# A change to a kernel

A Trainium2 kernel in raw Bass. Each change is traced through the code before it is run; then its result is given, and at the end why.

## The inputs

From the reference program:

~~~python
D_MODEL = 1024
BATCH = 1
SEQ = 512
DEPTH = 1
LRU_WIDTH = 512
LRU_BLOCKS = 8
LRU_BLOCK_DIM = LRU_WIDTH // LRU_BLOCKS
LRU_CONV = 4
LRU_C = 8.0
N_HEADS = 8
HEAD_DIM = 64
ATT_WIDTH = N_HEADS * HEAD_DIM
MIX_WIDTH = LRU_WIDTH + ATT_WIDTH
IN_WIDTH = 2 * LRU_WIDTH + 3 * ATT_WIDTH
MOBA_BLOCK = 256
MOBA_TOPK = 3
Q_CHUNK = 32
D_FF = 3072
FFN_CONV = 3
PLE_DIM = 256
EPS = 1e-6
NEG = -1e30
kernel_name = "hymba_rglru_moba_convffn_ple"
_drawn_inputs = setup_inputs
def setup_inputs(seed: int = 0) -> dict:
    key = jax.random.key(seed)
    ks = jax.random.split(key, 24)
    f32 = jnp.float32
    def nrm(k, shape, scale):
        return jax.random.normal(k, shape, f32) * scale
    def gain(k, shape):
        return 1.0 + 0.05 * jax.random.normal(k, shape, f32)
    u = jax.random.uniform(ks[9], (DEPTH, LRU_WIDTH), f32, 0.9, 0.999)
    a0 = u ** (1.0 / LRU_C)
    lru_lambda = jnp.log(a0) - jnp.log1p(-a0)
    return {
        "x": nrm(ks[0], (BATCH, SEQ, D_MODEL), 1.0),
        "p": nrm(ks[1], (DEPTH, BATCH, SEQ, PLE_DIM), 1.0),
        "ln_mix": gain(ks[2], (DEPTH, D_MODEL)),
        "w_in": nrm(ks[3], (DEPTH, D_MODEL, IN_WIDTH), D_MODEL ** -0.5),
        "conv_w": nrm(ks[4], (DEPTH, LRU_CONV, LRU_WIDTH), LRU_CONV ** -0.5),
        "conv_b": nrm(ks[5], (DEPTH, LRU_WIDTH), 0.01),
        "gate_a_w": nrm(ks[6], (DEPTH, LRU_BLOCKS, LRU_BLOCK_DIM, LRU_BLOCK_DIM), LRU_BLOCK_DIM ** -0.5),
        "gate_a_b": nrm(ks[7], (DEPTH, LRU_WIDTH), 0.01),
        "gate_x_w": nrm(ks[8], (DEPTH, LRU_BLOCKS, LRU_BLOCK_DIM, LRU_BLOCK_DIM), LRU_BLOCK_DIM ** -0.5),
        "gate_x_b": nrm(ks[10], (DEPTH, LRU_WIDTH), 0.01),
        "lru_lambda": lru_lambda,
        "q_gain": gain(ks[11], (DEPTH, HEAD_DIM)),
        "k_gain": gain(ks[12], (DEPTH, HEAD_DIM)),
        "w_out": nrm(ks[13], (DEPTH, MIX_WIDTH, D_MODEL), MIX_WIDTH ** -0.5),
        "ln_ffn": gain(ks[14], (DEPTH, D_MODEL)),
        "w_up": nrm(ks[15], (DEPTH, D_MODEL, 2 * D_FF), D_MODEL ** -0.5),
        "ffn_conv_w": nrm(ks[16], (DEPTH, FFN_CONV, D_FF), FFN_CONV ** -0.5),
        "ffn_conv_b": nrm(ks[17], (DEPTH, D_FF), 0.01),
        "w_down": nrm(ks[18], (DEPTH, D_FF, D_MODEL), D_FF ** -0.5),
        "ln_ple": gain(ks[19], (DEPTH, D_MODEL)),
        "w_ple_gate": nrm(ks[20], (DEPTH, D_MODEL, D_MODEL), D_MODEL ** -0.5),
        "w_ple_proj": nrm(ks[21], (DEPTH, PLE_DIM, D_MODEL), PLE_DIM ** -0.5),
    }
def setup_inputs(seed=0):
    import zlib
    import numpy as np
    out = dict(_drawn_inputs(seed))
    spreads = {}
    factors = {'gate_a_b': 64.0,
     'gate_x_b': 60.922,
     'q_gain': 6.474,
     'k_gain': 7.162,
     'ffn_conv_b': 8.0,
     'ln_ple': 7.356,
     'conv_b': 2.798}
    for name, (base, spread) in spreads.items():
        noise = np.random.default_rng([zlib.crc32(name.encode()), seed]).standard_normal(out[name].shape)
        drawn = base * np.exp(spread * noise) if base else spread * noise
        out[name] = __import__('jax').numpy.asarray(drawn.astype(out[name].dtype))
    for name, factor in factors.items():
        out[name] = (out[name] * factor).astype(out[name].dtype)
    return out
~~~

## The kernel

This version passes the check below. Parts that the changes do not touch are left out, as marked.

~~~python
from contextlib import ExitStack
import concourse.bass as bass
from concourse import mybir
F32 = mybir.dt.float32
F32R = mybir.dt.float32r
I32 = mybir.dt.int32
ALU = mybir.AluOpType
ACT = mybir.ActivationFunctionType
AX = mybir.AxisListType
P = 128
T = 512
TT = T // P
D = 1024
KD = D // P
LRU = 512
LT = LRU // P
HEADS = 8
DH = 64
PAIRS = HEADS // 2
FF = 3072
FT = FF // P
PLE = 256
EPS = 1e-6
NEG = -1e30
RING = 4
CW = 1024
KB = 1024
C_XL = 0
C_GL = C_XL + LT
C_Q = C_GL + LT
C_K = C_Q + 4
C_V = C_K + 4
C_OL = C_V + 4
C_OA = C_OL + 4
C_UP = C_OA + 4
PHASES = 3
PH_CHUNKS = 2 * FT // PHASES + KD
PH_PAIRS = FT // PHASES // 2
C_PP = C_UP + PHASES * PH_CHUNKS
C_PG = C_PP + 1
C_PQ = C_PG + KD
N_CHUNKS = C_PQ + 1
V_LN_MIX, V_CONV_W, V_CONV_B, V_BA, V_BX, V_LAM = 0, 8, 24, 28, 32, 40
V_LN_FFN, V_LN_PLE, V_QG, V_KG, NA = 44, 52, 60, 61, 62
V_FCW, V_FCB, NB = NA, NA + 3 * FT, 4 * FT
NV = NA + NB
def score_bank(st, b):
    return {4: 7, 5: 0, 6: 1}[b] if st == 1 else b
def score_tiles(st):
    e = st % 2
    o = 1 - e if st < 2 else e
    return [(h, i, score_bank(st, b), c0) for h, i, b, c0 in ((e, 3, 4, 0), (o, 2, 5, 0), (o, 1, 6, P if st < 2 else 2 * P), (e, 0, 6, 0))]
def score_order():
    halves = (((0, 6, 0), (3, 4, 0)), ((2, 5, 0), (1, 6, P)))
    order = []
    for half, tiles in enumerate(halves):
        start = 0
        for i, b, c0 in tiles:
            for term in range(3):
                order.append((start, half, term, i, b, c0))
                start += (i + 1) * P
    return [step[1:] for step in sorted(order)]
STEPS = 2 * PAIRS
V_ORDER = (0, 1, 2, 3)
TURNED = [(0, 0, 512, (0,)), (512, 1, 512, (1, 3)), (1024, 2, 256, (2,))]
PV_BANK = 7
TEND = 0
FILL_BANK = [2, 3, 7, 3, 3, 3, 3, 3]
OA_BANK = [3, 4, 5, 6, 0, 1, 2, 7]
S_OFF = {3: 0, 2: 512, 0: 896, 1: 1024}
PT_OFF = {0: 0, 1: 512, 3: 896, 2: 1024}
S_COLS = 1280
DOWN = [(0, 0), (1, 0), (0, 1), (1, 1), (2, 0), (2, 1), (3, 0), (3, 1)]
HALF = T // 2
B11, B22, T6, T7, T4, T3, T1 = range(7)
def up_chunk(f, half):
    return C_UP + f // 8 * PH_CHUNKS + f % 8 * 2 + half
def down_chunk(n):
    return C_UP + n // KD * PH_CHUNKS + 16 + n % KD
def down_index(c):
    ph, i = divmod(c - C_UP, PH_CHUNKS)
    return ph * KD + i - 16 if 0 <= ph < PHASES and i >= 16 else None
def whole_count(c):
    if c < C_UP:
        return c - (RING - 1)
    return c - (RING - 1) - KD * min((c - C_UP) // PH_CHUNKS, PHASES)
def slope(h):
    return 2.0 ** (-8.0 * (h + 1) / HEADS)
def build(nc, x, x_t, p_t, lead_in, weights, vectors, gates, out):
    with ExitStack() as ctx:
        arena = 203 * KB
        base = [nc.sbuf_base + 31 & ~31]
        def at(name, shape, offset, dt=F32):
            return nc.alloc_sbuf_tensor_at(name, shape, dt, offset=base[0] + offset)
        def sem(name):
            return ctx.enter_context(nc.semaphore(name))
        raw = [at(f"raw{s}", [P, CW], 4 * KB * s) for s in range(RING)]
        whi = [at(f"whi{s}", [P, CW], 4 * KB * (4 + s), F32R) for s in range(RING)]
        wlo = [at(f"wlo{s}", [P, CW], 4 * KB * (8 + s), F32R) for s in range(RING)]
        res = at("res", [P, KD, T], 48 * KB)
        uhi = at("uhi", [P, KD, T], 64 * KB, F32R)
        ulo = at("ulo", [P, KD, T], 80 * KB, F32R)
        BIG = 96 * KB
        xtok = at("xtok", [P, TT, D], BIG)
        lx = at("lx", [P, LT, T], BIG)
        lt = at("lt", [P, LT, T], BIG + 8 * KB)
        mixhi = at("mixhi", [P, KD, T], BIG + 16 * KB, F32R)
        mixlo = at("mixlo", [P, KD, T], BIG + 32 * KB, F32R)
        li = at("li", [P, LT, T], BIG + 24 * KB)
        lq = at("lq", [P, LT, T], BIG + 40 * KB)
        qk_tok = [at("qtok", [P, TT, T], BIG + 48 * KB), at("ktok", [P, TT, T], BIG + 56 * KB)]
        prob = [at(f"prob{i}", [P, S_COLS], BIG + off * KB) for i, off in enumerate((48, 53, 8, 68))]
# ... lines 113 to 133 left out
        TMP = 192 * KB
# ... lines 135 to 143 left out
        ident = at("ident", [P, P], C0)
        ones = at("ones", [P, P], C0 + 512)
        ones_r = at("ones_r", [P, P], C0 + 2560, F32R)
        vec = at("vec", [P, NV], C0 + 1024)
        sp4 = at("sp4", [P, LT], C0 + 1664)
        small = at("small", [P, 48], C0 + 1696)
        ssq = at("ssq", [P, 2, TT * HEADS], C0 + 1888)
        sm = at("sm", [P, 2, 20], C0 + 2400)
        qg4 = at("qg4", [P, PAIRS], C0 + 2272)
        diag_hi, diag_lo = at("diag_hi", [P, T], TMP + 6 * KB, F32R), at("diag_lo", [P, T], TMP + 4 * KB, F32R)
        acc_hi, acc_lo = at("acc_hi", [P, T], TMP, F32R), at("acc_lo", [P, T], TMP + 2 * KB, F32R)
        rstd_hi = at("rstd_hi", [P, TT], C0 + 1728, F32R)
        lead = at("lead", [P, KD + 2 * P], TMP + 6 * KB)
        wg = at("wg", [P, P], 211 * KB)
        junk = [at("junk0", [P, D], TMP + 2 * KB), at("junk1", [P, D], 207 * KB)]
        ptok = at("ptok", [P, 2, T], 207 * KB)
        pThi = at("pThi", [P, 2, T], 176 * KB, F32R)
        pTlo = at("pTlo", [P, 2, T], 181 * KB, F32R)
        ss1, rstd1 = (small[:, 4 * i:4 * i + 4] for i in range(2))
        rstd_lo = small[:, 12:16]
        z4, az4, e4, w4, s4, q4, h4 = (small[:, 16 + 4 * i:20 + 4 * i] for i in range(7))
        lam4 = vec[:, V_LAM:V_LAM + LT]
        spe4 = at("spe4", [P, LT], C0 + 2304)
        hb12 = at("hb12", [P, 3 * LT], C0 + 2336)
        assert C0 + 2560 + 512 <= 207 * KB and base[0] + 219 * KB <= nc.sbuf_usable_end
        def parts(st):
            return score_tiles(st)
        def parts_upto(st):
            return sum(len(parts(i)) for i in range(st))
        psum = ctx.enter_context(nc.psum_tensor("psum", [P, 8 * 512], F32))
        bank = [psum[:, 512 * i:512 * (i + 1)] for i in range(8)]
        cell = psum[:, :].rearrange("p (b w) -> p b w", w=HALF)
        SETS = ((0, 1, 3, 4), (5, 6, 7, 2))
        mbank = [bank[i] for i in (3, 4, 0, 1, 2, 5, 6, 7)]
        def up_bank(f, half):
            return mbank[4 * (f // 2 % 2) + 2 * (f % 2) + half]
        slab_in = [sem(f"slab_in{k}") for k in range(KD)]
        raw_in = [sem(f"raw_in{s}") for s in range(RING)]
        w_hi, w_lo = sem("w_hi"), sem("w_lo")
        chunk_done = sem("chunk_done")
        x_in = [sem(f"x_in{j}") for j in range(TT)]
        vec_in, gw_in, p_in = sem("vec_in"), sem("gw_in"), sem("p_in")
        half_in = [sem(f"half_in{k}") for k in range(KD + 1)]
        half_hi, half_lo, xl_done = sem("half_hi"), sem("half_lo"), sem("xl_done")
        wg_ok = sem("wg_ok")
        ident_ok, dist_ok, pool_step = sem("ident_ok"), sem("dist_ok"), sem("pool_step")
        sp_step, sp_ok = sem("sp_step"), sem("sp_ok")
        exp_lam, exp_ok_lru, row_sq = sem("exp_lam"), sem("exp_ok_lru"), sem("row_sq")
        u_hi, u_lo = sem("u_hi"), sem("u_lo")
        ss_step, ms_ok, std_ok, rstd_ok = sem("ss_step"), sem("ms_ok"), sem("std_ok"), sem("rstd_ok")
        ones_ok, rstd_split, acc_split = sem("ones_ok"), sem("rstd_split"), sem("acc_split")
        diag_ok, bc_done, rbc_ok = sem("diag_ok"), sem("bc_done"), sem("rbc_ok")
        lx_ok = sem("lx_ok")
        xs_ok, tap_ok, conv_step, gs_ok, gelu_ok = (sem(n) for n in ("xs_ok", "tap_ok", "conv_step", "gs_ok", "gelu_ok"))
        gw_hi, gw_lo, xc_hi, xc_lo = sem("gw_hi"), sem("gw_lo"), sem("xc_hi"), sem("xc_lo")
# ... lines 199 to 226 left out
        def _(sp):
            def load(c, s):
                if isinstance(c, int) and c < 2 * RING:
                    sp.wait_ge(half_lo, 2 * (c - RING) + 3)
                elif isinstance(c, int) and down_index(c - RING) is not None:
                    sp.wait_ge(d_lo, 2 * (down_index(c - RING) + 1))
                    sp.wait_ge(w_sum, 2 * (down_index(c - RING) + 1))
                elif isinstance(c, int):
                    sp.wait_ge(w_lo, whole_count(c - RING))
                else:
                    sp.wait_ge(w_lo, c - (2 * RING - 1))
                sp.dma_start(raw[s][:, :], weights[bass.ds(c * P, P), :]).then_inc(raw_in[s], 16)
            def load_slab(k):
                sp.dma_start(res[:, k, :], x_t[:, k, :]).then_inc(slab_in[k], 16)
            def load_x(j):
                sp.dma_start(xtok[:, j, :], x[j * P:(j + 1) * P, :]).then_inc(x_in[j], 16)
            def load_half(k):
                half_cols = slice((k % 2) * LRU, (k % 2 + 1) * LRU)
                sp.dma_start(raw[k // 2][:, half_cols], weights[(k // 2) * P:(k // 2 + 1) * P, half_cols]).then_inc(half_in[k], 16)
            load_slab(0)
            sp.dma_start(raw[0][:, 2 * P:LRU], weights[0:P, 2 * P:LRU]).then_inc(half_in[KD], 16)
            load_slab(1)
            load_half(1)
            load_slab(2)
            load_half(2)
            sp.dma_start(vec[:, :], vectors[:, :]).then_inc(vec_in, 16)
            load_slab(3)
            load_half(3)
            load_x(0)
            load_slab(4)
            load_half(4)
            load_slab(5)
            load_half(5)
# ... lines 260 to 266 left out
            load_x(3)
            sp.dma_start(gw[:, :, :], gates[:, :, :]).then_inc(gw_in, 16)
            for m in range(1, LT):
                load(C_GL + m, m)
# ... lines 271 to 288 left out
            def key_out(p):
                sp.wait_ge(qkT_lo, PAIRS + p + 1)
                for half in (upper, lower):
                    sp.dma_start(k_more[p][half, :, :].bitcast(F32), kT[p][lower, :, :].bitcast(F32)).then_inc(k_out[p - 1], 16)
            def key_twice(p):
                sp.wait_ge(k_out[p - 1], 32)
                sp.dma_start(kT[p][lower, :, :].bitcast(F32), kT[p][upper, :, :].bitcast(F32)).then_inc(k_two[p - 1], 16)
# ... lines 296 to 316 left out
        def _(pool):
            nc.gpsimd.memset(ones[:, :], 1.0).then_inc(ident_ok, 1)
            nc.gpsimd.memset(ident[:, :], 0.0).then_inc(pool_step, 1)
            pool.wait_ge(pool_step, 1)
            nc.gpsimd.affine_select(out=ident[:, :], in_=ident[:, :], compare_op=ALU.not_equal, fill=1.0, base=0,
                                    pattern=[[-1, P]], channel_multiplier=1).then_inc(ident_ok, 1)
            nc.gpsimd.iota(iota[:, :], pattern=[[1, T]], base=-(T - P), channel_multiplier=-1).then_inc(pool_step, 1)
            pool.wait_ge(pool_step, 2)
            nc.gpsimd.tensor_copy(dist[:, :], iota[:, :]).then_inc(pool_step, 1)
            pool.wait_ge(pool_step, 3)
            nc.gpsimd.affine_select(out=dist[:, :], in_=dist[:, :], compare_op=ALU.is_ge, fill=NEG, base=T - P,
                                    pattern=[[-1, T]], channel_multiplier=1).then_inc(dist_ok, 1)
            def lo_part(c, s):
                pool.wait_ge(w_hi, whole_count(c) if isinstance(c, int) else c - (RING - 1))
                nc.gpsimd.tensor_tensor(wlo[s][:, 0:CW // 2], raw[s][:, 0:CW // 2], whi[s][:, 0:CW // 2].bitcast(F32), ALU.subtract)
                nc.gpsimd.tensor_tensor(wlo[s][:, CW // 2:CW], raw[s][:, CW // 2:CW], whi[s][:, CW // 2:CW].bitcast(F32),
                                        ALU.subtract).then_inc(w_lo, 1)
            for n in range(KD + 1):
                k = max(n - 1, 0)
                w = slice(n * 2 * P if n else P, (n + 1) * 2 * P) if n < 2 else slice((k % 2) * LRU, (k % 2 + 1) * LRU)
                pool.wait_ge(half_hi, n + 1)
                nc.gpsimd.tensor_tensor(wlo[k // 2][:, w], raw[k // 2][:, w] if n else lead[:, KD + P:KD + 2 * P],
                                        whi[k // 2][:, w].bitcast(F32), ALU.subtract).then_inc(half_lo, 1)
            for c in range(RING, 2 * RING):
                lo_part(c, c % RING)
            pool.wait_ge(gw_hi, 1)
            nc.gpsimd.tensor_tensor(gwlo[:, :, :], gw[:, :, :], gwhi[:, :, :].bitcast(F32), ALU.subtract).then_inc(gw_lo, 1)
            with pool.Fori(2, C_OA // RING) as i:
                for s in range(RING):
                    lo_part(s + i * RING, s)
            def att_split(pair):
                pool.wait_ge(att_ok, 2 * pair + 2)
                pool.wait_ge(att_hi, pair + 1)
                nc.gpsimd.tensor_tensor(mixlo[:, LT + pair, :], tmp[:, 3, :], mixhi[:, LT + pair, :].bitcast(F32),
                                        ALU.subtract).then_inc(att_lo, 1)
            def both_parts(c, s):
                pool.wait_ge(raw_in[s], 16 * (c // RING))
                pool.wait_ge(chunk_done, c - (RING - 1))
                nc.gpsimd.tensor_copy(whi[s][:, :], raw[s][:, :]).then_inc(w_hi, 1)
                lo_part(c, s)
            pool.wait_ge(prob_ok, 4)
            both_parts(C_OA, 0)
            pool.wait_ge(prob_ok, 6)
            both_parts(C_OA + 1, 1)
            att_split(0)
            pool.wait_ge(prob_ok, 10)
            both_parts(C_OA + 2, 2)
            att_split(1)
            pool.wait_ge(prob_ok, 14)
            both_parts(C_OA + 3, 3)
            att_split(2)
            def first_sum(n):
                c = down_chunk(n)
                s, quarter = c % RING, raw[c % RING][:, :].rearrange("p (b w) -> p b w", w=HALF)
                pool.wait_ge(raw_in[s], 16 * (c // RING))
                if n >= RING:
                    pool.wait_ge(x_low[n % RING], 16 * (n // RING))
                nc.gpsimd.tensor_tensor(ws[n % RING][:, 4, :], quarter[:, 2, :], quarter[:, 3, :], ALU.add).then_inc(s1_ok, 1)
            def down_low(n):
                s = down_chunk(n) % RING
                pool.wait_ge(d_hi, 4 * n + 1)
                nc.gpsimd.tensor_tensor(wlo[s][:, 0:CW // 2], raw[s][:, CW // 2:CW], whi[s][:, 0:CW // 2].bitcast(F32),
                                        ALU.subtract).then_inc(d_lo, 1)
                pool.wait_ge(d_hi, 4 * n + 2)
                nc.gpsimd.tensor_tensor(wlo[s][:, CW // 2:CW], ws[n % RING][:, 0:2, :].rearrange("p b w -> p (b w)"),
                                        whi[s][:, CW // 2:CW].bitcast(F32), ALU.subtract).then_inc(d_lo, 1)
                pool.wait_ge(d_hi, 4 * n + 4)
                pool.dma_start(xlo[s][:, :], ws[n % RING][:, 2:5, :].rearrange("p b w -> p (b w)"), accum_op=ALU.add).then_inc(x_low[s], 16)
            for ph in range(PHASES):
                for i in range(16):
# ... lines 387 to 389 left out
                    lo_part(c, c % RING)
                for i in range(KD):
                    if i < KD - 1:
                        first_sum(KD * ph + i + 1)
                    down_low(KD * ph + i)
            for c in range(C_PP, N_CHUNKS):
                lo_part(c, c % RING)
            left = slice(0, T // 2)
            pool.wait_ge(mul_ok, KD)
            nc.gpsimd.tensor_tensor(fin[:, KD - 1, left], sg[:, KD - 1, left], res[:, KD - 1, left], ALU.add).then_inc(left_out, 1)
        @block.scalar
        def _(act):
            act.dma_start(lead[:, :], lead_in[:, :]).then_inc(half_in[0], 16)
            def hi_part(c, s, use_done=True):
                act.wait_ge(raw_in[s], (c - s) * (16 // RING) if not isinstance(c, int) else 16 * (c // RING))
                if use_done:
                    act.wait_ge(chunk_done, c - (RING - 1))
                nc.scalar.activation(whi[s][:, :], raw[s][:, :], ACT.Copy).then_inc(w_hi, 1)
            def square_x(j):
                act.wait_ge(x_in[j], 16)
                if j:
                    act.wait_ge(row_sq, j - 1)
                nc.scalar.activation(junk[0][:, :], xtok[:, j, :], ACT.Square, accum_out=ss1[:, j:j + 1]).then_inc(row_sq, 1)
            def norm_x(c):
                act.wait_ge(slab_in[c], 16)
                nc.scalar.activation(uhi[:, c, :], res[:, c, :], ACT.Copy,
                                     scale=lead[:, c:c + 1]).then_inc(u_hi, 1)
            def hi_half(k):
                h = slice((k % 2) * LRU, (k % 2 + 1) * LRU)
                act.wait_ge(half_in[k], 16)
                nc.scalar.activation(whi[k // 2][:, h], raw[k // 2][:, h], ACT.Copy).then_inc(half_hi, 1)
            act.wait_ge(ident_ok, 1)
            nc.scalar.activation(ones_r[:, :], ones[:, :], ACT.Copy).then_inc(ones_ok, 1)
            act.wait_ge(half_in[0], 16)
            norm_x(0)
            act.wait_ge(half_hi, 2)
            for k in range(1, KD):
                norm_x(k)
                hi_half(k)
                if k == 4:
                    act.wait_ge(sp_step, 1)
                    nc.scalar.activation(e4, az4, ACT.Exp, scale=-1.0).then_inc(exp_lam, 1)
                    square_x(0)
            hi_part(4, 0)
            square_x(2)
            square_x(3)
# ... lines 436 to 446 left out
            def tap(m):
                act.wait_ge(xs_ok, m + 1)
                nc.scalar.activation(bank[m][:, :], lq[:, m, :], ACT.Identity,
                                     bias=vec[:, V_CONV_B + m:V_CONV_B + m + 1],
                                     scale=vec[:, V_CONV_W + 3 * LT + m:V_CONV_W + 3 * LT + m + 1]).then_inc(tap_ok, 1)
            def keep_conv(m):
                act.wait_ge(conv_step, 3 * (m + 1))
                if m < 2:
                    nc.scalar.activation(xchi[:, m, :], bank[m][:, :], ACT.Copy).then_inc(xc_hi, 1)
                nc.scalar.activation(lx[:, m, :], bank[m][:, :], ACT.Copy).then_inc(lx_ok, 1)
            def hi_conv(m):
                act.wait_ge(lx_ok, m + 1)
                act.wait_ge(gates_done, 2)
                nc.scalar.activation(xchi[:, m % 2, :], lx[:, m, :], ACT.Copy).then_inc(xc_hi, 1)
# ... lines 461 to 499 left out
            def qk_squares(w):
                act.wait_ge(rstd_ok, 1)
                act.wait_ge(chunk_done, C_Q + 4 * (w + 1))
                for j in range(TT):
                    if w:
                        act.wait_ge(red_ok, j + 1)
                    nc.scalar.activation(tmp[:, j, :], bank[4 * w + j][:, :], ACT.Square, scale=rstd1[:, j:j + 1]).then_inc(sq_ok, 1)
            def qk_sqrt(w):
                act.wait_ge(qk_ms, w + 1)
                nc.scalar.activation(ssq[:, w, :], ssq[:, w, :], ACT.Sqrt).then_inc(qk_std, 1)
            def qk_turned(w):
                if w == 0:
                    act.wait_ge(qg_ok, HEADS)
                for r in range(PAIRS):
                    act.wait_ge(qk_t, PAIRS * w + r + 1)
                    gain = qg4[:, r:r + 1] if w == 0 else vec[:, V_KG:V_KG + 1]
                    nc.scalar.activation(kT[r][:, 0, :] if w else qT[0][:, r, :], bank[4 * w + r][:, :], ACT.Copy, scale=gain).then_inc(qkT_hi, 1)
            qk_squares(0)
            for m in range(LT):
# ... lines 519 to 537 left out
            def exps(st, some=slice(0, 4)):
                for n, (e, i, _, _) in list(enumerate(parts(st)))[some]:
                    v = prob[(2 * (st // 2) + e) % 4][:, S_OFF[i]:S_OFF[i] + (i + 1) * P]
                    act.wait_ge(logit_ok, parts_upto(st) + n + 1)
                    nc.scalar.activation(v, v, ACT.Exp, bias=sm[:, st % 2, n:n + 1], scale=-1.0,
                                         accum_out=sm[:, st % 2, 10 + n:11 + n]).then_inc(exp_ok, 1)
            def top_scale(st):
                act.wait_ge(rinv_ok, st + 1)
                for n, (e, i, _, _) in enumerate(parts(st)):
                    if i >= TT - 2:
                        v = prob[(2 * (st // 2) + e) % 4][:, S_OFF[i]:S_OFF[i] + (i + 1) * P]
                        nc.scalar.activation(v, v, ACT.Copy, scale=sm[:, st % 2, 15 + n:16 + n]).then_inc(top_ok, 1)
# ... lines 550 to 557 left out
            def move_values(h):
                act.wait_ge(pv_done, h + 1)
                if h:
                    act.wait_ge(att_ok, h)
                to, of = DH * (h % 2), DH * (1 - h % 2)
                nc.scalar.activation(tmp[to:to + DH, 2, :], bank[PV_BANK][of:of + DH, :], ACT.Copy).then_inc(pv_moved, 1)
            def hi_att(pair):
                act.wait_ge(att_ok, 2 * pair + 2)
                nc.scalar.activation(mixhi[:, LT + pair, :], tmp[:, 3, :], ACT.Copy).then_inc(att_hi, 1)
# ... lines 567 to 588 left out
            def norm_hi(m):
                act.wait_ge(res_add, m + 1)
                nc.scalar.activation(uhi[:, m, :], res[:, m, :], ACT.Copy,
                                     scale=vec[:, m + V_LN_FFN:m + V_LN_FFN + 1]).then_inc(u_hi, 1)
            def square(m):
                if m >= 4:
                    act.wait_ge(acc_ok, m - 3)
                nc.scalar.activation(tmp[:, m % 4, :], res[:, m, :], ACT.Square).then_inc(sqr, 1)
            for s in range(4):
                norm_hi(2 * s)
# ... lines 599 to 610 left out
            def tap_up(f):
                act.wait_ge(g_out, f + 1)
                nc.scalar.activation(ytile[f % 4], up_bank(f, 0), ACT.Identity, bias=0.0,
                                     scale=vec[:, f + V_FCW + 2 * FT:f + V_FCW + 2 * FT + 1]).then_inc(f_tap, 1)
            def gelu_up(f):
                act.wait_ge(f_conv, f * 2 + 2)
                nc.scalar.activation(ytile[f % 4], ytile[f % 4], ACT.Gelu_apprx_tanh,
                                     bias=vec[:, f + V_FCB:f + V_FCB + 1]).then_inc(f_gelu, 1)
            def act_pair(pair):
                act.wait_ge(f_prod, 2 * pair + 2)
                nc.scalar.activation(yquad[pair % 2][:, 3, :], up_bank(2 * pair + 1, 1)[:, HALF:T], ACT.Copy).then_inc(y_copy, 1)
                act.wait_ge(y_copy, pair + 1)
                act.wait_ge(chunk_done, C_UP + pair // PH_PAIRS * PH_CHUNKS)
                nc.scalar.activation(ahi[:, pair % PH_PAIRS, 0:2, :], yquad[pair % 2][:, 0:4:3, :], ACT.Copy).then_inc(act_hi, 1)
                act.wait_ge(t_ok, 5 * (pair + 1))
                nc.scalar.activation(ahi[:, pair % PH_PAIRS, 2:7, :], ts[:, :, :], ACT.Copy).then_inc(act_hi, 1)
            def down_high(n):
# ... lines 628 to 630 left out
                act.wait_ge(chunk_done, c - (RING - 1))
                nc.scalar.activation(whi[s][:, 0:CW // 2], raw[s][:, CW // 2:CW], ACT.Copy).then_inc(d_hi, 1)
                act.wait_ge(w_sum, 2 * n + 1)
                nc.scalar.activation(whi[s][:, CW // 2:CW], sums[:, 0:2 * HALF], ACT.Copy).then_inc(d_hi, 1)
# ... lines 635 to 639 left out
            def high(c):
                if down_index(c) is None:
                    hi_part(c, c % RING)
                else:
                    down_high(down_index(c))
            def norm_ple(j):
                act.wait_ge(d_step, 6 * (4 * (PHASES - 1) + j + 1))
                for m in (2 * j, 2 * j + 1):
                    nc.scalar.activation(uhi[:, m, :], res[:, m, :], ACT.Copy,
                                         scale=vec[:, V_LN_PLE + m:V_LN_PLE + m + 1]).then_inc(u_hi, 1)
            def square_ple(m):
                if m >= 4:
                    act.wait_ge(acc_ok, KD + m - 3)
                nc.scalar.activation(tmp[:, m % 4, :], res[:, m, :], ACT.Square).then_inc(sqr, 1)
            def keep_pp(t):
                if t < TT - 1:
                    act.wait_ge(pp_done, t + 1)
                else:
                    act.wait_ge(chunk_done, C_PP + 1)
                nc.scalar.activation(pp[:, t, :], mbank[t][:, :], ACT.Copy).then_inc(pp_ok, 1)
# ... lines 660 to 701 left out
            def sigmoid(n, m, c):
                act.wait_ge(gate_ok, n + 1)
                nc.scalar.activation(sg[:, m, c], sg[:, m, c], ACT.Sigmoid).then_inc(sig_ok, 1)
# ... lines 705 to 709 left out
                    hi_part(C_PG + RING + m, (C_PG + m) % RING)
                sigmoid(m, m, slice(0, T))
            for half in range(2):
                sigmoid(KD - 1 + half, KD - 1, slice(half * (T // 2), (half + 1) * (T // 2)))
            act.wait_ge(left_out, 1)
            act.dma_start(out[:, KD - 1, 0:T // 2], fin[:, KD - 1, 0:T // 2]).then_inc(out_done, 16)
        @block.vector
        def _(dve):
            V = nc.vector
            def split_u(m, n, gain):
                dve.wait_ge(u_hi, n + 1)
                V.scalar_tensor_tensor(ulo[:, m, :], res[:, m, :],
                                       lead[:, m:m + 1] if gain == V_LN_MIX else vec[:, m + gain:m + gain + 1], uhi[:, m, :].bitcast(F32),
                                       ALU.mult, ALU.subtract).then_inc(u_lo, 1)
            dve.wait_ge(half_in[0], 16)
            V.tensor_scalar(wg[:, :], lead[:, KD:KD + P], lead[:, 0:1], None, ALU.mult).then_inc(wg_ok, 1)
            V.tensor_copy(whi[0][:, P:2 * P], lead[:, KD + P:KD + 2 * P]).then_inc(half_hi, 1)
            dve.wait_ge(half_in[KD], 16)
            V.tensor_copy(whi[0][:, 2 * P:LRU], raw[0][:, 2 * P:LRU]).then_inc(half_hi, 1)
            for c in range(2):
                split_u(c, c, V_LN_MIX)
            dve.wait_ge(vec_in, 16)
            V.scalar_tensor_tensor(az4, lam4, -1.0, lam4, ALU.mult, ALU.max).then_inc(sp_step, 1)
            for c in range(2, KD):
                split_u(c, c, V_LN_MIX)
            dve.wait_ge(x_in[1], 16)
            V.tensor_tensor_reduce(junk[1][:, :], xtok[:, 1, :], xtok[:, 1, :], 1.0, 0.0, ALU.mult, ALU.add,
                                   ss1[:, 1:2]).then_inc(ss_step, 1)
            dve.wait_ge(ss_step, 1)
            dve.wait_ge(row_sq, 3)
# ... lines 740 to 747 left out
            def step(ins):
                ins.then_inc(sp_step, 1)
                steps[0] += 1
                dve.wait_ge(sp_step, steps[0])
# ... lines 752 to 767 left out
            def conv(m):
                dve.wait_ge(tap_ok, m + 1)
                for k in range(1, 4):
                    w = V_CONV_W + (3 - k) * LT + m
                    V.scalar_tensor_tensor(bank[m][:, k:T], lq[:, m, 0:T - k], vec[:, w:w + 1], bank[m][:, k:T],
                                           ALU.mult, ALU.add).then_inc(conv_step, 1)
                    dve.wait_ge(conv_step, 3 * m + k)
            def scale_x(m):
                if m < LT - 1:
                    dve.wait_ge(xl_done, m + 1)
                else:
                    dve.wait_ge(chunk_done, LT)
                V.tensor_tensor(lq[:, m, :], bank[m][:, :], rbc[:, :], ALU.mult).then_inc(xs_ok, 1)
            def lo_conv(m):
                dve.wait_ge(xc_hi, m + 1)
                if m < 2:
                    dve.wait_ge(lx_ok, m + 1)
                V.tensor_tensor(xclo[:, m % 2, :], bank[m][:, :] if m < 2 else lx[:, m, :], xchi[:, m % 2, :].bitcast(F32),
                                ALU.subtract).then_inc(xc_lo, 1)
            def scale_g(m):
                dve.wait_ge(chunk_done, C_GL + m + 1)
                V.tensor_tensor(lg[:, m, :], bank[4 + m][:, :], rbc[:, :], ALU.mult).then_inc(gs_ok, 1)
# ... lines 790 to 800 left out
            scale_g(1)
            V.tensor_scalar(hb12[:, :], vec[:, V_BA:V_BA + 3 * LT], 0.5, None, ALU.mult).then_inc(sp_ok, 1)
            scale_g(2)
            scale_g(3)
            n_step = [0]
            def lru_next(ins):
                ins.then_inc(lru_step, 1)
                n_step[0] += 1
                dve.wait_ge(lru_step, n_step[0])
            def den(m):
                dve.wait_ge(i_ok, 2 * m + 2)
                dve.wait_ge(lx_ok, m + 1)
                lru_next(V.scalar_tensor_tensor(li[:, m, :], li[:, m, :], 1.0, lx[:, m, :], ALU.add, ALU.mult))
                dve.wait_ge(tanh_ok, m + 1)
                V.scalar_tensor_tensor(lx[:, m, :], lq[:, m, :], 1.0, lt[:, m, :], ALU.add, ALU.mult).then_inc(den_ok, 1)
                dve.wait_ge(den_ok, m + 1)
                lru_next(V.tensor_scalar(lx[:, m, :], lx[:, m, :], -1.0, 1.0, ALU.mult, ALU.add))
            def scan(m):
                dve.wait_ge(sqrt_ok, m + 1)
                lru_next(V.scalar_tensor_tensor(lt[:, m, :], lq[:, m, :], 1.0, lt[:, m, :], ALU.add, ALU.mult))
                lru_next(V.memset(lt[:, m, 0:1], 0.5))
                lru_next(V.tensor_tensor(li[:, m, :], li[:, m, :], lt[:, m, :], ALU.mult))
                lru_next(V.tensor_tensor_scan(lt[:, m, :], lx[:, m, :], li[:, m, :], 0.0, ALU.mult, ALU.add))
                dve.wait_ge(gelu_ok, m + 1)
                V.tensor_tensor(lq[:, m, :], lt[:, m, :], lg[:, m, :], ALU.mult).then_inc(y_ok, 1)
            def y_split(m):
                dve.wait_ge(y_hi, m + 1)
                V.tensor_tensor(mixlo[:, m, :], lq[:, m, :], mixhi[:, m, :].bitcast(F32), ALU.subtract).then_inc(y_lo, 1)
            def qk_sums(w):
                for j in range(TT):
                    dve.wait_ge(sq_ok, TT * w + j + 1)
                    V.tensor_reduce(ssq[:, w, j * HEADS:(j + 1) * HEADS], tmp[:, j, :].rearrange("p (h d) -> p h d", d=DH),
                                    AX.X, ALU.add).then_inc(red_ok, 1)
                dve.wait_ge(red_ok, TT * (w + 1))
                V.tensor_scalar(ssq[:, w, :], ssq[:, w, :], 1.0 / DH, EPS, ALU.mult, ALU.add).then_inc(qk_ms, 1)
# ... lines 836 to 846 left out
            def qk_split(w):
                for r in range(PAIRS):
                    dve.wait_ge(qkT_hi, PAIRS * w + r + 1)
                    gain = qg4[:, r:r + 1] if w == 0 else vec[:, V_KG:V_KG + 1]
                    hi, lo = (kT[r][:, n, :] if w else qT[n][:, r, :] for n in range(2))
                    V.scalar_tensor_tensor(lo, bank[4 * w + r][:, :], gain, hi.bitcast(F32), ALU.mult, ALU.subtract).then_inc(qkT_lo, 1)
            for m in range(LT):
                if m == 0:
# ... lines 855 to 894 left out
            def normalise(st):
                dve.wait_ge(exp_ok, parts_upto(st + 1))
                k = len(parts(st))
                V.reciprocal(sm[:, st % 2, 15:15 + k], sm[:, st % 2, 10:10 + k]).then_inc(rinv_ok, 1)
                dve.wait_ge(rinv_ok, st + 1)
                for n, (e, i, _, _) in enumerate(parts(st)):
                    if i >= TT - 2:
                        continue
                    v = prob[(2 * (st // 2) + e) % 4][:, S_OFF[i]:S_OFF[i] + (i + 1) * P]
                    V.tensor_scalar(v, v, sm[:, st % 2, 15 + n:16 + n], None, ALU.mult).then_inc(prob_ok, 1)
            def add_lru(m):
                if m % 2:
                    dve.wait_ge(chunk_done, C_OL + m // 2 + 1)
                else:
                    dve.wait_ge(half_done, m // 2 + 1)
                V.tensor_tensor(res[:, m, :], res[:, m, :], bank[FILL_BANK[m]][:, :], ALU.add).then_inc(part_ok, 1)
            def v_split(n):
                j = V_ORDER[n]
                dve.wait_ge(v_hi, n + 1)
                V.scalar_tensor_tensor(vs[:, j, :, DH:2 * DH], bank[j][:, :].rearrange("p (h d) -> p h d", d=DH), rstd1[:, j:j + 1],
                                       vs[:, j, :, 0:DH].bitcast(F32), ALU.mult, ALU.subtract).then_inc(v_lo, 1)
# ... lines 916 to 924 left out
            def att_split(pair):
                dve.wait_ge(att_ok, 2 * pair + 2)
                dve.wait_ge(att_hi, pair + 1)
                V.tensor_tensor(mixlo[:, LT + pair, :], tmp[:, 3, :], mixhi[:, LT + pair, :].bitcast(F32),
                                ALU.subtract).then_inc(att_lo, 1)
            def add_values(h):
                dve.wait_ge(pv_moved, h + 1)
                if h % 2 == 0 and h:
                    dve.wait_ge(att_lo, h // 2)
                r = slice(DH * (h % 2), DH * (h % 2 + 1))
                V.tensor_tensor(tmp[r, 3, :], bank[PV_BANK][r, :], tmp[r, 2, :], ALU.add).then_inc(att_ok, 1)
# ... lines 936 to 950 left out
            def add_square(m):
                dve.wait_ge(sqr, m + 1)
                if m == 0:
                    V.tensor_copy(acc[:, :], tmp[:, 0, :]).then_inc(acc_ok, 1)
                else:
                    dve.wait_ge(acc_ok, m)
                    V.tensor_tensor(acc[:, :], acc[:, :], tmp[:, m % 4, :], ALU.add).then_inc(acc_ok, 1)
            dve.wait_ge(part_ok, KD)
            for s in range(4):
                dve.wait_ge(chunk_done, C_OA + s + 1)
                for m in (2 * s, 2 * s + 1):
                    V.tensor_tensor(res[:, m, :], res[:, m, :], bank[OA_BANK[m]][:, :], ALU.add).then_inc(res_add, 1)
                    dve.wait_ge(res_add, m + 1)
                for m in (2 * s, 2 * s + 1):
# ... lines 965 to 967 left out
            def split_sum(n):
                dve.wait_ge(acc_ok, n * KD)
                V.tensor_copy(acc_hi[:, :], acc[:, :]).then_inc(acc_split, 1)
                dve.wait_ge(acc_split, 2 * n - 1)
                V.tensor_tensor(acc_lo[:, :], acc[:, :], acc_hi[:, :].bitcast(F32), ALU.subtract).then_inc(acc_split, 1)
# ... lines 973 to 978 left out
            def up_gate(f):
                dve.wait_ge(chunk_done, up_chunk(f, 0) + 1)
                V.tensor_tensor(up_bank(f, 0), up_bank(f, 0), rbc[:, :], ALU.mult).then_inc(g_out, 1)
            def up_conv(f):
                g, y = up_bank(f, 0), ytile[f % 4]
                dve.wait_ge(f_tap, f + 1)
                for k in range(1, 3):
                    w = f + V_FCW + (2 - k) * FT
                    V.scalar_tensor_tensor(y[:, k:T], g[:, 0:T - k], vec[:, w:w + 1], y[:, k:T], ALU.mult, ALU.add).then_inc(f_conv, 1)
                    dve.wait_ge(f_conv, f * 2 + k)
            def up_value(f):
                dve.wait_ge(chunk_done, up_chunk(f, 1) + 1)
                V.tensor_tensor(up_bank(f, 1), up_bank(f, 1), rbc[:, :], ALU.mult).then_inc(v_out, 1)
            def up_product(f):
                dve.wait_ge(v_out, f + 1)
                dve.wait_ge(f_gelu, f + 1)
                v, y = up_bank(f, 1), ytile[f % 4]
                if f % 2:
                    V.tensor_tensor(v, v, y, ALU.mult).then_inc(f_prod, 1)
                else:
                    V.tensor_tensor(v[:, HALF:T], v[:, HALF:T], y[:, HALF:T], ALU.mult)
                    V.tensor_tensor(y[:, 0:HALF], v[:, 0:HALF], y[:, 0:HALF], ALU.mult).then_inc(f_prod, 1)
# ... lines 1001 to 1012 left out
            def low_plain(pair):
                dve.wait_ge(act_hi, 2 * pair + 1)
                V.tensor_tensor(alo[:, pair % PH_PAIRS, 0:2, :], yquad[pair % 2][:, 0:4:3, :], ahi[:, pair % PH_PAIRS, 0:2, :].bitcast(F32),
                                ALU.subtract).then_inc(act_lo, 1)
            def low_sums(pair):
                dve.wait_ge(act_hi, 2 * pair + 2)
                dve.wait_ge(t_ok, 5 * (pair + 1))
                V.tensor_tensor(alo[:, pair % PH_PAIRS, 2:7, :], ts[:, :, :], ahi[:, pair % PH_PAIRS, 2:7, :].bitcast(F32),
                                ALU.subtract).then_inc(act_lo, 1)
            def weight_sums_1(n):
                c = down_chunk(n)
                s, quarter = c % RING, raw[c % RING][:, :].rearrange("p (b w) -> p b w", w=HALF)
                dve.wait_ge(raw_in[s], 16 * (c // RING))
                if n >= RING:
                    dve.wait_ge(d_lo, 2 * (n - RING + 1))
                    dve.wait_ge(x_low[n % RING], 16 * (n // RING))
                V.tensor_tensor(ws[n % RING][:, 0:2, :], quarter[:, 0:2, :], quarter[:, 2:4, :], ALU.subtract).then_inc(w_sum, 1)
            def weight_sums_2(n):
                quarter = raw[down_chunk(n) % RING][:, :].rearrange("p (b w) -> p b w", w=HALF)
                V.tensor_tensor(ws[n % RING][:, 2:4, :], quarter[:, 0:2, :], quarter[:, 3:1:-1, :], ALU.add).then_inc(w_sum, 1)
# ... lines 1033 to 1037 left out
                def add(k, at_, src, op):
                    if k >= 2:
                        dve.wait_ge(d_step, 6 * n + k)
                    return V.tensor_tensor(r[:, at_, :], r[:, at_, :], src, op).then_inc(d_step, 1)
                def both(b, half):
                    return cell[:, 2 * b + half, :].unsqueeze(1).to_broadcast([P, 2, HALF])
# ... lines 1044 to 1050 left out
            def low_ple(j):
                for m in (2 * j, 2 * j + 1):
                    dve.wait_ge(u_hi, 2 * KD + m + 1)
                    V.scalar_tensor_tensor(ulo[:, m, :], res[:, m, :], vec[:, V_LN_PLE + m:V_LN_PLE + m + 1],
                                           uhi[:, m, :].bitcast(F32), ALU.mult, ALU.subtract).then_inc(u_lo, 1)
            def add_ple(m):
                dve.wait_ge(sqr, KD + m + 1)
                dve.wait_ge(acc_ok, KD + m)
                V.tensor_tensor(acc[:, :], acc[:, :], tmp[:, m % 4, :], ALU.add).then_inc(acc_ok, 1)
# ... lines 1060 to 1119 left out
            def scale_gate(m, c):
                V.tensor_tensor(sg[:, m, c], mbank[m][:, c], rbc[:, c], ALU.mult).then_inc(gate_ok, 1)
            def finish(n, m, c, projected):
                dve.wait_ge(sig_ok, n + 1)
                V.tensor_tensor(sg[:, m, c], sg[:, m, c], projected, ALU.mult).then_inc(mul_ok, 1)
                dve.wait_ge(mul_ok, n + 1)
                V.tensor_tensor(fin[:, m, c], sg[:, m, c], res[:, m, c], ALU.add).then_inc(fin_ok, 1)
# ... lines 1127 to 1146 left out
        def _(pe):
            mm = nc.tensor.matmul
            def three(o, ahi, alo, bhi, blo, start, stop, shared=False):
                mm(o, ahi, bhi, start=start, stop=False, skip_group_check=shared)
                mm(o, ahi, blo, start=False, stop=False, skip_group_check=shared)
                return mm(o, alo, bhi, start=False, stop=stop, skip_group_check=shared)
# ... lines 1153 to 1175 left out
            def x_lru(k):
# ... lines 1177 to 1194 left out
                for m in range(first, LT):
                    if k == 0 and m == 2:
                        pe.wait_ge(half_lo, 2)
                    last = mm(bank[m][:, :], wlo[s][:, w[m]], uhi[:, k, :], start=False, stop=False)
                if k % 2:
                    last.then_inc(chunk_done, 1)
            def x_lru_last(m):
                for k in (KD - 2, KD - 1):
                    if m == 0:
                        pe.wait_ge(u_lo, k + 1)
                        pe.wait_ge(half_lo, k + 2)
                    w = slice((k % 2) * LRU + m * P, (k % 2) * LRU + (m + 1) * P)
                    last = three(bank[m][:, :], whi[3][:, w], wlo[3][:, w], uhi[:, k, :], ulo[:, k, :], False, k == KD - 1)
                last.then_inc(xl_done if m < LT - 1 else chunk_done, 1)
            def row_scale():
                pe.wait_ge(ident_ok, 2)
                pe.wait_ge(ones_ok, 1)
                pe.wait_ge(diag_ok, 2 * TT)
                mm(bank[7][:, :], ones_r[:, :], diag_hi[:, :], start=True, stop=False)
                mm(bank[7][:, :], ones_r[:, :], diag_lo[:, :], start=False, stop=True).then_inc(bc_done, 1)
# ... lines 1215 to 1242 left out
            def turn(w):
                pe.wait_ge(qk_norm_ok, TT * (w + 1))
                for r in range(PAIRS):
                    for j in range(TT):
                        last = nc.tensor.transpose(bank[4 * w + r][:, j * P:(j + 1) * P],
                                                   qk_tok[w][:, j, r * P:(r + 1) * P], ident[:, :])
                    last.then_inc(qk_t, 1)
# ... lines 1250 to 1383 left out
            for s in range(2):
                pe.wait_ge(res_add, s + 1)
                channels(C_UP + s, s, mbank[s][:, :], uhi, ulo, 0, late, True, False, done=False,
                         before=(lambda k: pe.wait_ge(u_lo, KD + k + 1)) if s == 0 else None)
            for s in range(2):
                channels(C_UP + s, s, mbank[s][:, :], uhi, ulo, late, 2, False, True, w0=late,
                         before=(lambda k: pe.wait_ge(u_lo, KD + late + k + 1)) if s == 0 else None)
            def channel_sum(k):
                if k == 4:
                    pe.wait_ge(acc_split, 2)
                    mm(mbank[7][:, :], ones_r[:, :], acc_hi[:, :], start=True, stop=False)
                    mm(mbank[7][:, :], ones_r[:, :], acc_lo[:, :], start=False, stop=True).then_inc(sos_done, 1)
# ... lines 1396 to 1447 left out
            def project(s, t, o, c):
                for k in range(2):
                    w = slice(k * T + t * P, k * T + (t + 1) * P)
                    last = three(o, whi[s][:, w], wlo[s][:, w], pThi[:, k, c], pTlo[:, k, c], k == 0, k == 1)
                return last
# ... lines 1453 to 1458 left out
            def gate_first(k):
                pe.wait_ge(u_lo, 2 * KD + k + 1)
            def channel_sum_3(k):
                if k == 0:
                    pe.wait_ge(acc_split, 4)
                    mm(mbank[7][:, :], ones_r[:, :], acc_hi[:, :], start=True, stop=False)
                    mm(mbank[7][:, :], ones_r[:, :], acc_lo[:, :], start=False, stop=True).then_inc(sos_done, 1)
# ... lines 1466 to 1482 left out
def kernel(**inputs):
# ... lines 1484 to 1488 left out
    def chunk(w, r0, nk, c0, width):
        return w[r0:r0 + nk * P, c0:c0 + width].reshape(nk, P, width).transpose(1, 0, 2).reshape(P, nk * width)
    def columns(v):
        return v.reshape(-1, P).T
    w_in, w_out, w_up, w_down, w_pp, w_pg = (a[n] for n in ("w_in", "w_out", "w_up", "w_down", "w_ple_proj", "w_ple_gate"))
    chunks = [chunk(w_in, 2 * s * P, 2, 0, LRU) for s in range(LT)]
# ... lines 1495 to 1504 left out
    chunks += [chunk(w_pg, 0, KD, m * P, P) for m in range(KD)]
    chunks += [chunk(w_pp, 0, 2, T, T)]
    vectors = [columns(a["ln_mix"]), columns(a["conv_w"]), columns(a["conv_b"]), columns(a["gate_a_b"]), np.concatenate([a["gate_x_b"].reshape(2 * LT, DH).T] * 2),
               columns(a["lru_lambda"]), columns(a["ln_ffn"]), columns(a["ln_ple"]),
               np.concatenate([a["q_gain"]] * 2)[:, None], np.concatenate([a["k_gain"]] * 2)[:, None],
               columns(a["ffn_conv_w"]), columns(a["ffn_conv_b"])]
    gates = np.zeros((P, LT, P), np.float32)
    for b in range(2 * LT):
        e, m = b % 2, b // 2
        pair = (a["gate_a_w"][b], a["gate_x_w"][b])
        gates[DH * e:DH * (e + 1), m] = np.concatenate(pair if e == 0 else pair[::-1], axis=1)
    packed = {"x": a["x"], "x_t": a["x"].reshape(T, KD, P).transpose(2, 1, 0), "p_t": a["p"].reshape(T, 2, P).transpose(2, 1, 0),
              "lead_in": np.concatenate([columns(a["ln_mix"]), chunks[0][:, 0:2 * P]], axis=1), "weights": np.concatenate(chunks), "vectors": np.concatenate(vectors, axis=1), "gates": gates}
    nc = bacc.Bacc("TRN2", target_bir_lowering=False, num_devices=1, dynamic_dma_scratch_size=1024)
    arrays, args = {}, []
    for name, v in packed.items():
        v = np.ascontiguousarray(v)
        arrays[f"in_{name}"] = v
        args.append(nc.dram_tensor(f"in_{name}", list(v.shape), mybir.dt.from_np(v.dtype), kind="ExternalInput").ap())
    out = nc.dram_tensor("out", [P, KD, T], F32, kind="ExternalOutput").ap()
    build(nc, *args, out)
    r = run_bass_kernel_spmd(nc, [arrays], core_ids=[0])
    return r.results[0]["out"].transpose(2, 1, 0).reshape(1, T, D)
~~~

## The check

Each version is built for the chip and then run in the instruction-level simulator with its race detector on. The run must end, and the outputs must be finite and agree with the reference within bounds. A version can fail by a data race, a semaphore race, a deadlock, NaN or inf, wrong values, a read of memory that it has not written, or a refusal by the build. The simulator fills memory that was never written with NaN and refuses most reads of bytes that still belong to an earlier tile.

## Change 1, to the kernel above

~~~diff
--- before.py
+++ after.py
@@ -153,7 +153,9 @@
         diag_hi, diag_lo = at("diag_hi", [P, T], TMP + 6 * KB, F32R), at("diag_lo", [P, T], TMP + 4 * KB, F32R)
         acc_hi, acc_lo = at("acc_hi", [P, T], TMP, F32R), at("acc_lo", [P, T], TMP + 2 * KB, F32R)
         rstd_hi = at("rstd_hi", [P, TT], C0 + 1728, F32R)
-        lead = at("lead", [P, KD + 2 * P], TMP + 6 * KB)
+        LEAD = KD + 2 * P
+        first = at("first", [P, LEAD + T], 48 * KB - 4 * LEAD)
+        lead = at("lead", [P, LEAD], 48 * KB - 4 * LEAD)
         wg = at("wg", [P, P], 211 * KB)
         junk = [at("junk0", [P, D], TMP + 2 * KB), at("junk1", [P, D], 207 * KB)]
         ptok = at("ptok", [P, 2, T], 207 * KB)
@@ -183,7 +185,7 @@
         chunk_done = sem("chunk_done")
         x_in = [sem(f"x_in{j}") for j in range(TT)]
         vec_in, gw_in, p_in = sem("vec_in"), sem("gw_in"), sem("p_in")
-        half_in = [sem(f"half_in{k}") for k in range(KD + 1)]
+        half_in = [sem(f"half_in{k}") for k in range(1, KD + 1)]
         half_hi, half_lo, xl_done = sem("half_hi"), sem("half_lo"), sem("xl_done")
         wg_ok = sem("wg_ok")
         ident_ok, dist_ok, pool_step = sem("ident_ok"), sem("dist_ok"), sem("pool_step")
@@ -242,9 +244,9 @@
                 sp.dma_start(xtok[:, j, :], x[j * P:(j + 1) * P, :]).then_inc(x_in[j], 16)
             def load_half(k):
                 half_cols = slice((k % 2) * LRU, (k % 2 + 1) * LRU)
-                sp.dma_start(raw[k // 2][:, half_cols], weights[(k // 2) * P:(k // 2 + 1) * P, half_cols]).then_inc(half_in[k], 16)
-            load_slab(0)
-            sp.dma_start(raw[0][:, 2 * P:LRU], weights[0:P, 2 * P:LRU]).then_inc(half_in[KD], 16)
+                sp.dma_start(raw[k // 2][:, half_cols], weights[(k // 2) * P:(k // 2 + 1) * P, half_cols]).then_inc(half_in[k - 1], 16)
+            sp.dma_start(first[:, :], lead_in[:, :]).then_inc(slab_in[0], 16)
+            sp.dma_start(raw[0][:, 2 * P:LRU], weights[0:P, 2 * P:LRU]).then_inc(half_in[KD - 1], 16)
             load_slab(1)
             load_half(1)
             load_slab(2)
@@ -335,6 +337,8 @@
                 k = max(n - 1, 0)
                 w = slice(n * 2 * P if n else P, (n + 1) * 2 * P) if n < 2 else slice((k % 2) * LRU, (k % 2 + 1) * LRU)
                 pool.wait_ge(half_hi, n + 1)
+                if n == KD:
+                    pool.wait_ge(u_lo, 2)
                 nc.gpsimd.tensor_tensor(wlo[k // 2][:, w], raw[k // 2][:, w] if n else lead[:, KD + P:KD + 2 * P],
                                         whi[k // 2][:, w].bitcast(F32), ALU.subtract).then_inc(half_lo, 1)
             for c in range(RING, 2 * RING):
@@ -399,7 +403,6 @@
             nc.gpsimd.tensor_tensor(fin[:, KD - 1, left], sg[:, KD - 1, left], res[:, KD - 1, left], ALU.add).then_inc(left_out, 1)
         @block.scalar
         def _(act):
-            act.dma_start(lead[:, :], lead_in[:, :]).then_inc(half_in[0], 16)
             def hi_part(c, s, use_done=True):
                 act.wait_ge(raw_in[s], (c - s) * (16 // RING) if not isinstance(c, int) else 16 * (c // RING))
                 if use_done:
@@ -416,11 +419,10 @@
                                      scale=lead[:, c:c + 1]).then_inc(u_hi, 1)
             def hi_half(k):
                 h = slice((k % 2) * LRU, (k % 2 + 1) * LRU)
-                act.wait_ge(half_in[k], 16)
+                act.wait_ge(half_in[k - 1], 16)
                 nc.scalar.activation(whi[k // 2][:, h], raw[k // 2][:, h], ACT.Copy).then_inc(half_hi, 1)
             act.wait_ge(ident_ok, 1)
             nc.scalar.activation(ones_r[:, :], ones[:, :], ACT.Copy).then_inc(ones_ok, 1)
-            act.wait_ge(half_in[0], 16)
             norm_x(0)
             act.wait_ge(half_hi, 2)
             for k in range(1, KD):
@@ -719,12 +721,12 @@
             def split_u(m, n, gain):
                 dve.wait_ge(u_hi, n + 1)
                 V.scalar_tensor_tensor(ulo[:, m, :], res[:, m, :],
-                                       lead[:, m:m + 1] if gain == V_LN_MIX else vec[:, m + gain:m + gain + 1], uhi[:, m, :].bitcast(F32),
+                                       lead[:, m:m + 1] if n < 2 else vec[:, m + gain:m + gain + 1], uhi[:, m, :].bitcast(F32),
                                        ALU.mult, ALU.subtract).then_inc(u_lo, 1)
-            dve.wait_ge(half_in[0], 16)
+            dve.wait_ge(slab_in[0], 16)
             V.tensor_scalar(wg[:, :], lead[:, KD:KD + P], lead[:, 0:1], None, ALU.mult).then_inc(wg_ok, 1)
             V.tensor_copy(whi[0][:, P:2 * P], lead[:, KD + P:KD + 2 * P]).then_inc(half_hi, 1)
-            dve.wait_ge(half_in[KD], 16)
+            dve.wait_ge(half_in[KD - 1], 16)
             V.tensor_copy(whi[0][:, 2 * P:LRU], raw[0][:, 2 * P:LRU]).then_inc(half_hi, 1)
             for c in range(2):
                 split_u(c, c, V_LN_MIX)
@@ -1514,7 +1516,7 @@
         pair = (a["gate_a_w"][b], a["gate_x_w"][b])
         gates[DH * e:DH * (e + 1), m] = np.concatenate(pair if e == 0 else pair[::-1], axis=1)
     packed = {"x": a["x"], "x_t": a["x"].reshape(T, KD, P).transpose(2, 1, 0), "p_t": a["p"].reshape(T, 2, P).transpose(2, 1, 0),
-              "lead_in": np.concatenate([columns(a["ln_mix"]), chunks[0][:, 0:2 * P]], axis=1), "weights": np.concatenate(chunks), "vectors": np.concatenate(vectors, axis=1), "gates": gates}
+              "lead_in": np.concatenate([columns(a["ln_mix"]), chunks[0][:, 0:2 * P], a["x"].reshape(T, KD, P)[:, 0].T], axis=1), "weights": np.concatenate(chunks), "vectors": np.concatenate(vectors, axis=1), "gates": gates}
     nc = bacc.Bacc("TRN2", target_bir_lowering=False, num_devices=1, dynamic_dma_scratch_size=1024)
     arrays, args = {}, []
     for name, v in packed.items():
~~~

### Trace

1. Hunks in order.
   - Allocation: `lead` moves from `TMP + 6 * KB` to `48 * KB - 4 * LEAD`; a new `first` [P, LEAD + T] starts at the same byte.
   - Semaphores: `half_in` has 8 entries instead of 9.
   - SP: `load_half(k)` increments `half_in[k - 1]`. `load_slab(0)` becomes a DMA of `lead_in` into `first` on `slab_in[0]`. The partial load of `raw[0]` uses `half_in[KD - 1]`.
   - Pool: a wait on `u_lo` >= 2 is added at n == KD.
   - ACT: the `lead` DMA and its wait go, and `hi_half` uses `half_in[k - 1]`.
   - DVE: `split_u` takes `lead` only for n < 2, the first wait is on `slab_in[0]`, and the second on `half_in[KD - 1]`.
   - Host: `lead_in` gains 512 columns of x.

2. Bytes of the new tensors. LEAD = 8 + 256 = 264, so 4*LEAD = 1056 and the start is 49152 - 1056 = 48096. `first` holds 776 fp32 = 3104 bytes, ending at 51200. `res` starts at 49152 and its slab 0 is 512 fp32 = 2048 bytes, ending at 51200. Hence `first[:, 264:776]` is exactly `res[:, 0, :]`, and slab 1 is untouched. Everything lies inside the arena, and the start is a multiple of 4, which the Trainium skill asks of an fp32 operand.

3. What else owns 48096 to 49152? `wlo[3]` lies at 4 KB * 11 = 45056 to 49152. So `lead` covers its columns (48096 - 45056)/4 = 760 to 1023. The early `wlo[3]` writes come from the Pool loop with k // 2 == 3: n = 7 (k = 6) writes columns 0:512, and n = 8 (k = 7) writes 512:1024. Only n = 8 touches `lead`.

4. Are all reads of `lead` finished before n = 8 writes? The printed readers are listed one by one.
   - Pool, n = 0: reads `lead[:, KD + P:KD + 2 * P]`. It comes earlier on the same engine, and each core handles its own 16 partitions in its own order, so n = 8 cannot overtake it within a partition.
   - ACT, `norm_x(0..7)`: reads `lead[:, c:c + 1]`. Pool n = 8 waits `half_hi` >= 9. The increments are two from DVE and one each from `hi_half(1..7)`, in total exactly 9. The value 9 therefore needs `hi_half(7)`, which follows `norm_x(7)` on ACT. The Trainium skill gives ACT a strict FIFO queue, with increments on completion, so `norm_x(7)` has read its scale.
   - DVE: the `wg` product, the copy into `whi[0][:, P:2 * P]`, `split_u(0)` and `split_u(1)`. The two `half_hi` increments do not cover the two `split_u` reads. The added `pool.wait_ge(u_lo, 2)` does, since `u_lo` is incremented in DVE order and the second increment is `split_u(1)`.

   The set is covered.

5. Could `split_u(2..7)` still read `lead`? The expression is now `lead[...] if n < 2 else vec[:, m + gain:...]`. The calls are `split_u(c, c, V_LN_MIX)`; for c = 2, n = 2 gives `vec[:, 2:3]`, and for c = 7 `vec[:, 7:8]`. `V_LN_MIX` is 0 and the host packs `columns(ln_mix)` first in `vectors`, so the values match. `dve.wait_ge(vec_in, 16)` stands before that loop. Later passes with another gain would need n < 2 to be misdirected. Their `u_hi` counts start after the first eight norms, though the calls themselves are left out; n below 2 there would wait on a count long reached, so the printed scheme implies n >= 8.

6. Does every reader of `lead` know that the DMA has landed? DVE waits `slab_in[0]` >= 16 before `wg`. ACT `norm_x(0)` waits `slab_in[0]`, and the later norms follow on that queue; this replaces the removed `half_in[0]` wait. Pool n = 0 waits `half_hi` >= 1. Can ACT supply that increment instead of DVE? ACT runs `act.wait_ge(half_hi, 2)` before `hi_half(1)`, so the first two are DVE's, and the first follows the DVE wait on `slab_in[0]`. A wait of 16 on one DMA with one semaphore is the full count.

7. Readers of `res[:, 0, :]`: `norm_x(0)` waits `slab_in[0]`, and `split_u(0)` waits `u_hi` >= 1. A PE read through `wg` would sit in x_lru, which is partly left out; `wg_ok` now itself follows `slab_in[0]`, since DVE waits for it first.

8. `half_in` indices. `range(1, KD + 1)` makes 8 semaphores, 0 to 7. `load_half(1..7)` uses 0 to 6, and `hi_half(1)` waits index 0, `hi_half(7)` index 6. The `raw[0][:, 2P:LRU]` load and the DVE wait both use index 7. No two DMAs share one. Every printed use is shifted, and no printed `half_in[KD]` remains.

9. Could the new Pool wait deadlock? `u_lo` = 2 needs `u_hi` = 2, thus `norm_x(1)`. That needs `half_hi` >= 2 from DVE, which needs `slab_in[0]` and `half_in[7]`, both from SP DMAs issued with no printed wait in front of them. Nothing in that chain waits for Pool or PE. SP's `load(c, s)` for chunks 4 to 7 waits on `half_lo` up to 9, which Pool n = 8 supplies later, after the loads involved.

10. Write after write on columns 760 to 1023: the SP DMA, then Pool n = 8, ordered through `slab_in[0]`, DVE and `half_hi`. PE reads `wlo[3]` in `x_lru_last` after `half_lo` >= 8 for k = 6 (columns 0:512) and >= 9 for k = 7, so it never sees the `lead` bytes. Does the old place matter? `TMP + 6 * KB` is shared with `diag_hi`, and `lead` simply leaves it.

11. Host layout. `columns(ln_mix)` is [128, 8], the chunk slice [128, 256], and `a["x"].reshape(T, KD, P)[:, 0].T` is [128, 512] with element x[t, 0, p], equal to `x_t[:, 0, :]`. The order 8, 256, 512 matches `first`, and the DRAM shape is taken from the array.

12. Name check: `first` is used in SP's closure. x_lru reads a `first` in `range(first, LT)`, which worked before when no printed outer name existed, so it must be bound locally there.

13. Weighing. The riskiest new access is Pool's n = 8 write of `wlo[3][:, 512:1024]` over `lead`. It is closed by `half_hi` >= 9 for ACT and by `pool.wait_ge(u_lo, 2)` for DVE. No fault follows from any printed line; the residue is a hidden use of `lead` or `half_in`. The forecast is that the version passes.

Verdict before the run: it passes the check (chance of passing: 88 in 100).

### Result

The version read memory that it had not written, or went out of bounds.

~~~text
RuntimeError: Attempt to read data for sbuf tensor lead_135 (id: 92) accessed memory that's potentially conflicting with
  - first_134 (line 94, 
~~~

## Trying a fix

The message says that a read through `lead` met bytes that belong to `first`; it is cut after "(line 94, ". The only fill of these bytes is the SP DMA `sp.dma_start(first[:, :], lead_in[:, :])`, so they belong to `first`. The DVE then waits on `slab_in[0]` and reads `lead[:, KD:KD + P]` and `lead[:, 0:1]` for `wg`, and ACT reads `lead[:, c:c + 1]` in `norm_x`. The order is right, but `lead` is a second tensor at the same bytes and never wrote them. The allocation of `first` set this off. The same slip holds for `res[:, 0, :]`: it starts at byte 49152, which is `first[:, 264:776]`, and `norm_x(0)` and `split_u(0)` read it through `res`. A repair has to make writer and readers use one tensor. Slices of one allocation serve all readers and keep the single DMA; aliasing only `lead` would leave slab 0 refused.

~~~diff
--- before.py
+++ after.py
@@ -98,5 +98,7 @@
         whi = [at(f"whi{s}", [P, CW], 4 * KB * (4 + s), F32R) for s in range(RING)]
         wlo = [at(f"wlo{s}", [P, CW], 4 * KB * (8 + s), F32R) for s in range(RING)]
-        res = at("res", [P, KD, T], 48 * KB)
+        LEAD = KD + 2 * P
+        stem = at("stem", [P, LEAD + KD * T], 48 * KB - 4 * LEAD)
+        res = stem[:, LEAD:LEAD + KD * T].rearrange("p (k t) -> p k t", t=T)
         uhi = at("uhi", [P, KD, T], 64 * KB, F32R)
         ulo = at("ulo", [P, KD, T], 80 * KB, F32R)
@@ -154,7 +156,6 @@
         acc_hi, acc_lo = at("acc_hi", [P, T], TMP, F32R), at("acc_lo", [P, T], TMP + 2 * KB, F32R)
         rstd_hi = at("rstd_hi", [P, TT], C0 + 1728, F32R)
-        LEAD = KD + 2 * P
-        first = at("first", [P, LEAD + T], 48 * KB - 4 * LEAD)
-        lead = at("lead", [P, LEAD], 48 * KB - 4 * LEAD)
+        first = stem[:, 0:LEAD + T]
+        lead = stem[:, 0:LEAD]
         wg = at("wg", [P, P], 211 * KB)
         junk = [at("junk0", [P, D], TMP + 2 * KB), at("junk1", [P, D], 207 * KB)]
~~~

`stem` covers bytes 48096 to 65536, so `res` keeps 49152 to 65536 and no total grows. The DMA, the `lead` reads and the slab 0 reads now share one tensor. `wlo[3]` still overwrites only the 1056 bytes of `lead`, after their last reads, and `mixlo` beside `lq` shows such partial overlap is accepted. The risks are a left-out line that needs `res` to be a tensor rather than a view, and a fault hidden behind the first. Chance of passing: 85 in 100.

The patched version failed with a data race.

~~~text
RaceCondition: Single-core race (core 0)
WRITE(wlo3_60) without proper synchronization with prior op READ(stem_61) which is Pool instruction #12, but this WRITE is only synchronized with Pool instructions through #10.
Prior Instruction I-497 :  PL TensorTensor wait:S[half_hi]>=1 out=[dt.float32r@wlo0_57_set+128:[[1024, 128], [1, 128]]] in=[dt.float32@stem_61_set+136:[[4360, 128], [1, 128]], dt.float32@whi0_53_set+128:[[1024, 128], [1, 128]]] op=AluOpType.subtract  update:S[half_lo]++1
Current Instruction I-514 :  PL TensorTensor wait:S[u_lo]>=2 out=[dt.float32r@wlo3_60_set+512:[[1024, 128], [1, 512]]] in=[dt.float32@raw3_52_set+512:[[1024, 128], [1, 512]], dt.float32@whi3_56_set+512:[[1024, 128], [1, 512]]] op=AluOpType.subtract  update:S[half_lo]++1
~~~

### A second try, on top of the first

The first try held: the build accepted the views, no read is refused, and a race that the refusal hid now shows. The prior instruction I-497 is the Pool subtract of n == 0. It reads `stem` from element 136, which is `lead[:, KD + P:KD + 2 * P]`. The current one, I-514, is n == KD, which writes `wlo[3]` from element 512 and so covers `lead`. The READ is Pool instruction #12, but the WRITE is synchronized with Pool only through #10. `pool.wait_ge(u_lo, 2)` covers DVE and `half_hi` >= 9 covers ACT; neither counts that Pool subtract. Step 4 took queue order as enough, which the check refuses. The move of `lead` under `wlo[3]` set it off. A repair has to wait for the completion of n == 0, whose increment is the first on `half_lo`.

~~~diff
--- before.py
+++ after.py
@@ -340,4 +340,5 @@
                 pool.wait_ge(half_hi, n + 1)
                 if n == KD:
+                    pool.wait_ge(half_lo, 1)
                     pool.wait_ge(u_lo, 2)
                 nc.gpsimd.tensor_tensor(wlo[k // 2][:, w], raw[k // 2][:, w] if n else lead[:, KD + P:KD + 2 * P],
~~~

Only the Pool loop increments `half_lo` in the printed lines, so a count of 1 means that n == 0 has completed its read. Eight increments precede n == KD, so the wait cannot deadlock, and the later ones follow the counted one in Pool order. The DVE reads end before `u_lo` reaches 2 and the ACT reads before `half_hi` reaches 9. What remains is a fault in a left-out line, which weighs little. Chance of passing: 91 in 100.

The patched version passed the check.

The two runs bear out the two halves in turn: views of one allocation end the refusal, and `pool.wait_ge(half_lo, 1)` ends the race; the patched version was not run on a chip. The views leave every byte and transfer in place. The wait adds only the order that the detector asked for and gives up nothing of the change: one DMA still fills `lead` and slab 0. No run tested the `res` view apart from the `lead` view. No other printed line needs mending.

## Why change 1 failed

The first rule, from the check's text and its message, is that bytes belong to the tensor that wrote them, and most reads through another tensor are refused. Before the change, `lead` and `res` slab 0 were each filled by a DMA under the name later read.

The second rule comes from the race detector: among compute instructions, a write over bytes that an earlier instruction reads needs a wait that counts the completion of that read, or of an instruction ordered after it, or an explicit drain, even when both stand on Pool. Before the change `lead` lay at `TMP + 6 * KB`, away from the write at n == KD.

For the refusal, the addresses stay the same and the data had landed before the reads, so the printed code shows only the checker objecting: no wrong byte is read. For the race, step 4's order within each core is what the program itself offered, and the detector does not count it. Both Pool instructions start at partition 0, so on each partition the same core does the read and the later write, in that order. The added wait therefore only quiets the check, as the views do.

The trace in hindsight. Step 2 found the overlap, `first[:, 264:776]` is exactly `res[:, 0, :]`, and asked only whether the bytes fit. Steps 6 and 7 then checked only that the DMA had landed. No step asked under which name `lead` and `res` slab 0 had been written, though the check as printed refuses most reads of bytes that still belong to an earlier tile.

Step 4 listed the very pair of the second fault, Pool's read at n = 0 and its write at n = 8, and dismissed it by order within each core. Its closing "The set is covered" is false for this check: `half_hi` and `u_lo` count ACT and DVE work, and neither counts the Pool read. Step 13 rightly called that write the riskiest access, but named closures for ACT and DVE alone. It is false where it says that no fault follows from any printed line, and so is its forecast.

Step 9 is also false in one sentence: the chain does depend on Pool, because ACT runs `act.wait_ge(ident_ok, 1)` before `norm_x(0)`. That is harmless, as Pool's `ones` memset increments `ident_ok` before its first wait. The byte counts in steps 2 and 3 hold.

To carry over. When a change loads several buffers with one transfer through a new overlapping tensor, check that each later read uses the same allocation, or a view of it, as the write; equal addresses and a correct semaphore do not satisfy this simulator. When a buffer moves under one that is written later, list its readers on the writing engine too, and see that the write's waits count a completion at or after each of those reads.
